# A change to a kernel

A Trainium2 kernel in raw Bass. Each change is traced through the code before it is run; then its result is given, and at the end why.

## The inputs

From the reference program:

~~~python
D_MODEL = 2048
BATCH = 1
SEQ = 512
DEPTH = 1
HEAD_DIM = 64
ATTN_GROUPS = ((128, 1), (512, 4), (2048, 16))
N_ATTN_GROUPS = len(ATTN_GROUPS)
ATTN_HEADS_PER_GROUP = 8
ATTN_HEADS = N_ATTN_GROUPS * ATTN_HEADS_PER_GROUP
ATTN_WIDTH = ATTN_HEADS * HEAD_DIM
ATTN_OUT_WIDTH = ATTN_HEADS_PER_GROUP * HEAD_DIM
ALIBI_MAX_BIAS = 8.0
RWKV_HEADS = 16
RWKV_WIDTH = RWKV_HEADS * HEAD_DIM
DECAY_LORA = 64
ICLR_LORA = 64
GATE_LORA = 160
N_DIRS = 2
N_BRANCHES = 2
RWKV_IN_WIDTH = 3 * RWKV_WIDTH + DECAY_LORA + ICLR_LORA + GATE_LORA
IN_WIDTH = 3 * ATTN_WIDTH + RWKV_IN_WIDTH + N_BRANCHES * D_MODEL
FFN_HIDDEN = -(-8 * D_MODEL // (3 * 256)) * 256
RMS_EPS = 1e-6
GN_EPS = 64e-5
L2_EPS = 1e-12
NEG_INF = -1e30
kernel_name = 'hybrid_dilated_attn_rwkv7_swiglu'
_drawn_inputs = setup_inputs
def setup_inputs(seed: int = 0) -> dict:
    key = jax.random.key(seed)
    ks = jax.random.split(key, 26)
    f32 = jnp.float32
    def nrm(k, shape, scale):
        return jax.random.normal(k, shape, f32) * scale
    L, C = DEPTH, RWKV_WIDTH
    ramp = jnp.linspace(-6.0, -1.0, C, dtype=f32)
    return {
        'x': nrm(ks[0], (BATCH, SEQ, D_MODEL), 1.0),
        'norm1_w': 1.0 + nrm(ks[1], (L, D_MODEL), 0.05),
        'w_in': nrm(ks[2], (L, D_MODEL, IN_WIDTH), D_MODEL ** -0.5),
        'b_gate': nrm(ks[3], (L, N_BRANCHES, D_MODEL), 0.1),
        'q_norm_w': 1.0 + nrm(ks[4], (L, HEAD_DIM), 0.05),
        'k_norm_w': 1.0 + nrm(ks[5], (L, HEAD_DIM), 0.05),
        'shift_mu_prev': jax.random.uniform(ks[6], (L, RWKV_IN_WIDTH), f32, 0.0, 0.5),
        'shift_mu_next': jax.random.uniform(ks[7], (L, RWKV_IN_WIDTH), f32, 0.0, 0.5),
        'decay_w0': ramp + nrm(ks[8], (L, N_DIRS, C), 0.1),
        'decay_w2': nrm(ks[9], (L, N_DIRS, DECAY_LORA, C), 0.5 * DECAY_LORA ** -0.5),
        'iclr_a0': nrm(ks[10], (L, N_DIRS, C), 0.1),
        'iclr_a2': nrm(ks[11], (L, N_DIRS, ICLR_LORA, C), 0.5 * ICLR_LORA ** -0.5),
        'gate_g2': nrm(ks[12], (L, GATE_LORA, C), GATE_LORA ** -0.5),
        'k_k': 0.85 + nrm(ks[13], (L, C), 0.05),
        'k_a': 1.0 + nrm(ks[14], (L, C), 0.05),
        'r_k': nrm(ks[15], (L, RWKV_HEADS, HEAD_DIM), 0.1),
        'ln_x_w': 1.0 + nrm(ks[16], (L, C), 0.05),
        'ln_x_b': nrm(ks[17], (L, C), 0.02),
        'w_branch_attn': nrm(ks[18], (L, ATTN_OUT_WIDTH, D_MODEL), ATTN_OUT_WIDTH ** -0.5),
        'w_branch_rwkv': nrm(ks[19], (L, C, D_MODEL), C ** -0.5),
        'w_out': nrm(ks[20], (L, D_MODEL, D_MODEL), D_MODEL ** -0.5),
        'norm2_w': 1.0 + nrm(ks[21], (L, D_MODEL), 0.05),
        'w_ffn_gate': nrm(ks[22], (L, D_MODEL, FFN_HIDDEN), D_MODEL ** -0.5),
        'w_ffn_up': nrm(ks[23], (L, D_MODEL, FFN_HIDDEN), D_MODEL ** -0.5),
        'w_ffn_down': nrm(ks[24], (L, FFN_HIDDEN, D_MODEL), FFN_HIDDEN ** -0.5),
    }
def setup_inputs(seed=0):
    import zlib
    import numpy as np
    out = dict(_drawn_inputs(seed))
    spreads = {}
    factors = {'b_gate': 4.112,
     'q_norm_w': 8.0,
     'k_norm_w': 8.0,
     'decay_w2': 4.689,
     'iclr_a0': 4.052,
     'k_k': 4.098,
     'k_a': 2.991,
     'ln_x_w': 3.573,
     'ln_x_b': 8.0}
    for name, (base, spread) in spreads.items():
        noise = np.random.default_rng([zlib.crc32(name.encode()), seed]).standard_normal(out[name].shape)
        drawn = base * np.exp(spread * noise) if base else spread * noise
        out[name] = __import__('jax').numpy.asarray(drawn.astype(out[name].dtype))
    for name, factor in factors.items():
        out[name] = (out[name] * factor).astype(out[name].dtype)
    return out
~~~

## The kernel

This version passes the check below. Parts that the changes do not touch are left out, as marked.

~~~python
from contextlib import ExitStack
import numpy as np
import concourse.bass as bass
from concourse import mybir
F32 = mybir.dt.float32
F32R = mybir.dt.float32r
ALU = mybir.AluOpType
ACT = mybir.ActivationFunctionType
AX = mybir.AxisListType
P = 128
SEQ, D_MODEL = 512, 2048
TT = SEQ // P
# ... lines 13 to 16 left out
ATTN_HEADS = 24
# ... lines 18 to 58 left out
def two_faced(nc, ctx, name, shape):
    with nc.sbuf_tensor(name + "_rounded", shape, F32R) as rounded:
        pass
    return rounded, ctx.enter_context(nc.sbuf_tensor(name + "_plain", shape, F32))
def weight_stream(nc, ctx, g, tag=""):
# ... lines 64 to 86 left out
        ins = sp.dma_start(g.w_raw[n.slot][:, at:at + k, :], view)
        ins.then_inc(g.w_landed[n.slot], 16)
        at += k
def split_hi(act, g, n, k, dmas=None):
    act.wait_ge(g.w_landed[n.slot], n.slot_count() if dmas is None else dmas)
    if n.c >= 2:
        act.wait_ge(g.w_used, n.count(2))
    act.copy(g.w_hi[n.slot][:, 0:k, :], g.w_raw[n.slot][:, 0:k, :]).then_inc(g.w_hi_ready, 1)
def split_lo(pool, g, n, k):
# ... lines 96 to 98 left out
    pool.tensor_tensor(g.w_lo[n.slot][:, 0:k, :], g.w_raw[n.slot][:, 0:k, :],
                       g.w_hi[n.slot][:, 0:k, :].bitcast(F32), ALU.subtract).then_inc(g.w_lo_ready, 1)
def products(pe, g, n, ks, bank, hi, lo, start=True, stop=True):
    ins = None
# ... lines 103 to 106 left out
        ins = pe.matmul(bank, wh, hi[:, ka, :], start=False, stop=stop and j == len(ks) - 1)
# ... lines 108 to 163 left out
AHEAD = 4
# ... lines 165 to 223 left out
def phase_scan(nc, g, a, zt, yt, nb, yb):
    w_in = a["w_in"].rearrange("l (k p) n -> (l p) k n", p=P)
    with ExitStack() as ctx:
        sb = lambda n, s, d=F32: ctx.enter_context(nc.sbuf_tensor(n, s, d))
        sem = nc.alloc_semaphore
# ... lines 229 to 231 left out
        with ExitStack() as early:
            early.enter_context(nc.sbuf_tensor("before_y", [P, 9 * CH], F32))
# ... lines 234 to 255 left out
        made, taken_dve, taken_act = sem("scan_made"), sem("scan_taken_dve"), sem("scan_taken_act")
# ... lines 257 to 288 left out
        with nc.Block() as block:
# ... lines 290 to 406 left out
            def _(act):
                def compact(dst, src, sem_taken):
                    act.copy(dst[0:CH, :, :], src[0:CH, :, 0:CH])
                    act.copy(dst[CH:P, :, :], src[CH:P, :, CH:P]).then_inc(sem_taken, 1)
                def spread(dst, src, sem_taken):
                    act.copy(dst[0:CH, :, 0:CH], src[0:CH, :, :])
                    act.copy(dst[CH:P, :, CH:P], src[CH:P, :, :]).then_inc(sem_taken, 1)
                def high(h):
# ... lines 415 to 418 left out
                    act.copy(hi_half(h), raw_half(w_raw, h)).then_inc(hi_ready, 1)
                def take_gate(c):
# ... lines 421 to 423 left out
                    act.copy(gate[c % 2][:, :], gbank[c % 2][:, :]).then_inc(gate_taken, 1)
                act.wait_ge(zeroed, N_ZERO)
                for slot in SLOTS:
# ... lines 427 to 430 left out
                    for name, which in ACT_SLOT:
# ... lines 432 to 440 left out
                        if name == "x1":
                            act.wait_ge(made, PE_AT["x1", n])
                            act.copy(x1[:, :, :], bank[0][:, :, :]).then_inc(taken_act, 1)
# ... lines 444 to 457 left out
                        elif name == "tv":
                            act.wait_ge(made, PE_AT["tv", n])
                            act.copy(v_t[st][:, :, :], bank[4][:, :, :]).then_inc(taken_act, 1)
                        elif name == "exps":
# ... lines 462 to 465 left out
                            act.activation(e_inv[:, :, :], cum[:, :, :], ACT.Exp, scale=DECAY_SCALE).then_inc(taken_act, 1)
# ... lines 467 to 477 left out
                        elif name == "y":
# ... lines 479 to 481 left out
                            act.copy(ordered(y_sb, s), bank[0][:, :, 0:CH]).then_inc(taken_act, 1)
# ... lines 483 to 491 left out
            def _(dve):
# ... lines 493 to 516 left out
                for slot in SLOTS:
# ... lines 518 to 521 left out
                    for name, which in DVE_SLOT:
# ... lines 523 to 549 left out
                        elif name == "decays":
# ... lines 551 to 555 left out
                            dve.tensor_tensor(flat(ex), flat(cum), sw, ALU.subtract).then_inc(taken_dve, 1)
# ... lines 557 to 590 left out
            def _(pe):
# ... lines 592 to 608 left out
                def stage(name, n, s, st):
# ... lines 610 to 642 left out
                    elif name == "tb":
                        before = [x for x in (n - AHEAD - 1, n - AHEAD - 2) if has_stage("state", x)]
                        if n >= 1:
                            pe.wait_ge(taken_act, ACT_AT["tb", n - 1])
                        if before:
                            pe.wait_ge(taken_dve, DVE_AT["state", before[0]])
# ... lines 649 to 689 left out
                def sum_bonus(b, slot, taken):
                    pe.wait_ge(b_chain, 2 * b + 2)
                    pe.wait_ge(gate_taken, min(taken, NGATE))
                    pe.matmul(bonus_bank(slot)[:, 0:HS], g.head_ones[:, :], b_in[:, 0, :], start=True, stop=True).then_inc(b_summed, 1)
# ... lines 694 to 718 left out
A0 = Q0 + 3 * (ATTN_HEADS // 2)
# ... lines 720 to 725 left out
NORMS = [x for x in range(Q0, G0) if (x - Q0) % 3 == 1 or ((x - Q0) % 3 == 0 and x < A0)]
# ... lines 727 to 751 left out
LAST_NORM = max(NORMS)
MIX = ("mix_rate", "mix_k", "mix")
def mix_slot(x):
    return G0 + 3 if x == LAST_NORM else x + 3
def taking(x):
    return "shift" if x < Q0 or A0 <= x < G0 else "take"
def finished(x):
    return "unit" if x in NORMS and x < A0 else taking(x)
def pro_pe(s):
    stages = [("open", s, 4 if s == A0 else 0)]
    if s - 2 in NORMS:
# ... lines 763 to 766 left out
    if n is not None:
        stages.append(("scores", n, 3))
    if m is not None:
# ... lines 770 to 780 left out
def pro_dve(s):
# ... lines 782 to 784 left out
    if s - 2 in NORMS:
        stages.append(("floor", s - 2))
    if unit_in(s) is not None:
        stages.append(("soft", unit_in(s)))
    if s - 2 in NORMS:
        stages.append(("unit", s - 2))
    if unit_in(s - 1) is not None:
        stages.append(("file", unit_in(s - 1)))
    if s - 3 in NORMS and A0 <= s - 3 < LAST_NORM:
# ... lines 794 to 803 left out
    if s == G0 + 3:
        for n in range(8):
            stages.append(("weigh", n))
            if n == 0:
                stages.append(("mix", LAST_NORM))
# ... lines 809 to 811 left out
def pro_act(s):
    stages = []
    n, m = unit_in(s), unit_in(s - 1)
    if n is not None and n % ATT_PER_PAIR == 0:
        stages.append(("by_residue", n // ATT_PER_PAIR))
    if m is not None and m % ATT_PER_PAIR == 0:
        stages += [("take_v0", m // ATT_PER_PAIR), ("take_v12", m // ATT_PER_PAIR)]
    if s - 2 in NORMS:
# ... lines 820 to 824 left out
    if m is not None:
        stages.append(("take_p", m))
    if n is not None:
        stages.append(("exp", n))
    if s - 1 in NORMS:
        stages.append(("square", s - 1))
# ... lines 831 to 845 left out
PE_DONE, DVE_DONE, ACT_DONE = (pro_counts(f) for f in (pro_pe, pro_dve, pro_act))
def phase_project(nc, g, a, zt, oat):
# ... lines 848 to 850 left out
    NH = 2 * N_SLOT
    with ExitStack() as ctx:
        sb = lambda n, s, d=F32: ctx.enter_context(nc.sbuf_tensor(n, s, d))
        ps = lambda n, s: ctx.enter_context(nc.psum_tensor(n, s, F32))
# ... lines 855 to 861 stand in the diff
            rows_a, rows_b = eb("rows_a", [P, P]), eb("rows_b", [P, P])
            with nc.sbuf_tensor("x_tok", [P, TT, D_MODEL], F32) as x_tok:
                pass
            lora = eb("lora", [P, 3, SEQ])
            (w_r, w_w), (a_r, w_a) = (two_faced(nc, early, n, [P, 2, RW]) for n in ("w_w", "w_a"))
            half_hi = eb("half_hi", [P, 2, RW], F32R)
            (g_r, w_gate), (tail_r, w_tail) = (two_faced(nc, early, n, [P, RW]) for n in ("w_gate", "w_tail"))
            g_hi, tail_hi = eb("g_hi", [P, RW], F32R), eb("tail_hi", [P, RW], F32R)
            (xw_r, x_w), (xa_r, x_a), (xt_r, x_tail) = (two_faced(nc, early, n, [P, SEQ]) for n in ("x_w", "x_a", "x_tail"))
# ... lines 871 to 873 left out
        q_sb, k_sb, v_sb = ([sb(f"{n}{i}", [P, SEQ]) for i in range(3)] for n in ("q_sb", "k_sb", "v_sb"))
        q_r, k_r, v_r = (sb(n, [P, SEQ]) for n in ("q_r", "k_r", "v_r"))
        v_tok = [sb(f"v_tok{i}", [P, 7 if i == 0 else 4, P]) for i in range(3)]
        s_sb, p_t = sb("s_sb", [P, 4, 2 * P]), sb("p_t", [P, 8, P])
        p_sb = [sb(f"p_sb{i}", [P, 4, 2 * P]) for i in range(2)]
        u_all = [sb(f"u_all{i}", [P, NP, SEQ]) for i in range(3)]
        negmax = [sb(f"negmax{i}", [P, 4]) for i in range(2)]
        mx_all, dn_all = ([sb(f"{n}{i}", [P, H, 4]) for i in range(3)] for n in ("mx_all", "dn_all"))
        b_mix, k_mix = ([sb(f"{n}{z}", [P, SEQ]) for z in range(2)] for n in ("b_mix", "k_mix"))
        sc_ps, pt_ps = ps("sc_ps", [P, 4, 2 * P]), ps("pt_ps", [P, 8, P])
        pv_ps, heads_ps = ps("pv_ps", [P, SEQ]), ps("heads_ps", [P, SEQ])
# ... lines 885 to 893 left out
        row_banks = (two_banks(sc_ps), two_banks(pt_ps), (pv_ps[:, :], heads_ps[:, :]))
        four_banks = two_banks(sc_ps) + two_banks(pt_ps)
        turn_banks = (pv_ps, heads_ps)
        x_landed = [sem(f"x_landed{t}") for t in range(TT)]
        zeroed, const_ready, norm1_landed, rows_landed = (sem(n) for n in ("zeroed", "const_ready", "norm1_landed", "rows_landed"))
        ssq_ready, ms_ready, rstd_ready, scaled_act, scaled_dve = (sem(n) for n in ("ssq_ready", "ms_ready", "rstd_ready", "scaled_act", "scaled_dve"))
        turned, high_ready, low_ready = (sem(n) for n in ("turned", "h_high_ready", "h_low_ready"))
        par_turned, par_ready = sem("par_turned"), sem("par_ready")
        att_consts, dist_abs, made_masks = sem("att_consts"), sem("dist_abs"), sem("made_masks")
        made, taken_dve, taken_act, chain = sem("pro_made"), sem("pro_taken_dve"), sem("pro_taken_act"), sem("pro_chain")
        w_landed = [sem(f"slab_w_landed{i}") for i in range(RING)]
        hi_ready, lo_ready, w_used = sem("slab_hi_ready"), sem("slab_lo_ready"), sem("slab_w_used")
# ... lines 906 to 911 stand in the diff
        rates_landed, mix_stored = sem("rates_landed"), sem("mix_stored")
        row_loads = []
        def rows(name, src, n):
            at = PARAMS[name][0]
            t, at = (rows_a, at) if at < N_PARAM_A else (rows_b, at - N_PARAM_A)
# ... lines 917 to 941 left out
        def out_of(x):
            return out[(x - Q0) % NOUT]
        def norm_before(x):
            i = NORMS.index(x)
            return NORMS[i - 1] if i else None
        with nc.Block() as block:
            @block.sync
            def _(sp):
# ... lines 950 to 967 left out
                def store(x):
                    if Q0 <= x < N_SLOT:
                        row = slab_rows(x)[1]
                        sp.wait_ge(taken_dve, DVE_DONE[finished(x), x])
                        sp.dma_start(zt[row:row + P, :], out_of(x)[:, :]).then_inc(out_stored[(x - Q0) % NOUT], 16)
# ... lines 973 to 982 left out
                for s in range(N_SLOT + 2):
# ... lines 984 to 994 left out
                    for j in jobs_in(s - 1):
                        sp.wait_ge(taken_act, ACT_DONE["job", j])
                        sp.dma_start(zt[job_row(j):job_row(j) + P, :], lout[:, j % NLOUT, :]).then_inc(l_stored[j % NLOUT], 16)
                    j, at = divmod(s - A0, ATT_PER_PAIR)
                    if s == A0 - 1:
# ... lines 1000 to 1007 left out
                    if 0 <= j and j + 1 < NP:
                        if at == 1:
                            sp.wait_ge(taken_act, ACT_DONE["by_residue", j])
# ... lines 1011 to 1013 left out
                        elif at == 2:
                            sp.wait_ge(made, max(PE_DONE["scores", s - A0 - 1], PE_DONE["turn_v12", j]))
# ... lines 1016 to 1018 left out
                        elif at == 4:
                            sp.wait_ge(made, PE_DONE["scores", s - A0 - 1])
                            load_qk(1, j + 1)
                    weights(2 * s + 5)
                    if s == Q0:
                        sp.wait_ge(taken_act, ACT_DONE["bend", 0])
# ... lines 1025 to 1031 left out
                    if s - 2 in NORMS and s - 2 >= A0:
                        row = ROW_KK + ((s - 2 - A0) // 3) * P
                        sp.wait_ge(taken_dve, DVE_DONE["unit", s - 2])
                        sp.dma_start(zt[row:row + P, :], kk_out[:, :]).then_inc(kk_stored, 16)
                    if s - 1 in NORMS and s - 1 >= A0:
                        p = (s - 1 - A0) // 3
# ... lines 1038 to 1042 left out
                    for x in NORMS:
                        if x < A0 or mix_slot(x) != s:
                            continue
                        p = (x - A0) // 3
                        sp.wait_ge(taken_dve, DVE_DONE["mix", x])
# ... lines 1048 to 1051 left out
                    for j in {G0 + 3: (0, 1), G0 + 4: (2, 3)}.get(s, ()):
                        sp.wait_ge(taken_dve, DVE_DONE["weigh", 3 * j + 2])
# ... lines 1054 to 1058 left out
                sp.wait_ge(kk_stored, 16 * NPAIR)
# ... lines 1060 to 1062 left out
            def _(pool):
                pool.memset(g.ident[:, :], 0.0).then_inc(const_ready, 1)
                pool.memset(g.head_ones[:, :], 1.0).then_inc(const_ready, 1)
                pool.memset(neg_half[:, :], -0.5).then_inc(const_ready, 1)
                pool.memset(g.all_ones[:, :], 1.0).then_inc(const_ready, 1)
                pool.wait_ge(const_ready, 4)
                pool.affine_select(out=g.ident[:, :], in_=g.ident[:, :], compare_op=ALU.not_equal, fill=1.0,
                                   base=0, pattern=[[-1, P]], channel_multiplier=1).then_inc(const_ready, 1)
                pool.affine_select(out=g.head_ones[:, 0:64], in_=g.head_ones[:, 0:64], compare_op=ALU.is_ge,
                                   fill=0.0, base=63, pattern=[[0, 64]], channel_multiplier=-1).then_inc(const_ready, 1)
                pool.affine_select(out=g.head_ones[:, 64:128], in_=g.head_ones[:, 64:128], compare_op=ALU.is_ge,
                                   fill=0.0, base=-64, pattern=[[0, 64]], channel_multiplier=1).then_inc(const_ready, 1)
                attention_consts(pool, g, att_consts)
                for t in range(TT):
                    pool.wait_ge(ms_ready, t + 1)
                    pool.tensor_tensor(rstd[:, t:t + 1], ms[:, t:t + 1], neg_half[:, t:t + 1], ALU.pow).then_inc(rstd_ready, 1)
# ... lines 1079 to 1084 stand in the diff
                        scan_masks(pool, g, made_masks)
            @block.scalar
            def _(act):
                def high(h):
                    if h < NH + PRE_HI:
# ... lines 1090 to 1092 left out
                        act.copy(hi_half(h), raw_half(w_raw, h)).then_inc(hi_ready, 1)
                def square_sum(t):
                    act.wait_ge(x_landed[t], 16)
                    act.activation(junk, x_tok[:, t, :], ACT.Square, accum_out=ssq[:, t:t + 1]).then_inc(ssq_ready, 1)
                    act.wait_ge(ssq_ready, t + 1)
                def scale(t):
                    act.wait_ge(rstd_ready, t + 1)
                    act.activation(x_tok[:, t, 0:D_MODEL // 2], x_tok[:, t, 0:D_MODEL // 2], ACT.Copy, scale=rstd[:, t:t + 1]).then_inc(scaled_act, 1)
                def high_h(k):
# ... lines 1102 to 1104 left out
                    act.activation(g.h_hi[:, k, :], turn_banks[k % 2][:, :], ACT.Copy, scale=param(g, "norm1", k)).then_inc(high_ready, 1)
# ... lines 1106 to 1108 left out
                scale(3)
# ... lines 1110 to 1113 left out
                for s in range(N_SLOT):
                    for name, n in pro_act(s):
                        if name == "by_residue":
# ... lines 1117 to 1119 left out
                            for src, dst in ((q_sb, q_r), (k_sb, k_r), (v_sb, v_r)):
                                ins = act.copy(dst[:, :].rearrange("p (r m) -> p r m", r=16),
                                               src[2][:, :].rearrange("p (m r) -> p r m", r=16))
                            ins.then_inc(taken_act, 1)
                        elif name == "take_v0":
                            act.wait_ge(made, PE_DONE["turn_v0", n])
                            act.copy(v_tok[0][:, :, :], pt_ps[:, 0:7, :]).then_inc(taken_act, 1)
                        elif name == "take_v12":
                            act.wait_ge(made, PE_DONE["turn_v12", n])
                            act.copy(v_tok[1][:, :, :], pt_ps[:, 0:4, :])
                            act.copy(v_tok[2][:, :, :], pt_ps[:, 4:8, :]).then_inc(taken_act, 1)
                        elif name == "root":
                            act.wait_ge(taken_dve, DVE_DONE["floor", n])
                            act.activation(y[:, :], floor[:, :], ACT.Sqrt).then_inc(taken_act, 1)
                        elif name == "high":
                            high(n)
                        elif name == "take_p":
                            act.wait_ge(made, PE_DONE["turn_p", n])
                            nb = 8 if att_unit(n)[1] == 0 else 4
                            act.copy(p_t[:, 0:nb, :], pt_ps[:, 0:nb, :]).then_inc(taken_act, 1)
                        elif name == "exp":
                            j, gr, e = att_unit(n)
                            nk = 2 * P if gr == 0 else P
                            act.wait_ge(taken_dve, DVE_DONE["soft", n])
                            for t in range(4):
                                ins = act.activation(p_sb[n % 2][:, t, 0:nk], s_sb[:, t, 0:nk], ACT.Exp, bias=negmax[n % 2][:, t:t + 1],
                                                     accum_out=dn_all[gr][:, 2 * j + e, t:t + 1])
                            ins.then_inc(taken_act, 1)
                        elif name == "square":
                            act.wait_ge(taken_dve, DVE_DONE[taking(n), n])
                            before = norm_before(n)
# ... lines 1151 to 1157 stand in the diff
                            act.activation(lora[:, 1, :], lora[:, 1, :], ACT.Sigmoid)
                            act.activation(lora[0:32, 2, :], lora[0:32, 2, :], ACT.Sigmoid).then_inc(taken_act, 1)
                        elif name == "round":
                            act.wait_ge(w2_landed, 16 * 8)
                            if n in (2, 3):
                                act.wait_ge(lora_twice, 16 * 7)
                            above, below = slice(0, 64), slice(64, 128)
                            if n == 0:
                                act.copy(w_r[above, :, :], w_w[above, :, :])
                                ins = act.copy(half_hi[below, :, :], w_w[below, :, :])
                            elif n == 1:
                                act.copy(a_r[below, :, :], w_a[below, :, :])
                                ins = act.copy(half_hi[above, :, :], w_a[above, :, :])
                            elif n == 2:
                                act.copy(xw_r[:, :], x_w[:, :])
                                ins = act.copy(xa_r[:, :], x_a[:, :])
                            elif n == 3:
                                act.copy(xg_hi[:, :], lora[:, 1, :])
                                act.copy(xt_r[above, :], x_tail[above, :])
                                ins = act.copy(xt_hi[64:96, :], x_tail[64:96, :])
                            else:
                                act.copy(g_hi[:, :], w_gate[:, :])
                                act.copy(tail_r[0:32, :], w_tail[0:32, :])
                                act.copy(tail_hi[32:64, :], w_tail[32:64, :])
                                ins = act.copy(tail_r[64:96, :], w_tail[64:96, :])
                            ins.then_inc(taken_act, 1)
                        elif name == "job":
# ... lines 1185 to 1189 left out
                            if kind == "g":
                                act.copy(dst, src).then_inc(taken_act, 1)
                            else:
                                act.activation(dst, src, ACT.Sigmoid, bias=param(g, "w0" if kind == "w" else "a0", z * 8 + p)).then_inc(taken_act, 1)
                        elif name == "exp_top":
                            act.wait_ge(taken_dve, DVE_DONE["less_top", n])
                            act.activation(m_row[n], m_row[n], ACT.Exp).then_inc(taken_act, 1)
            @block.vector
            def _(dve):
# ... lines 1199 to 1212 left out
                def scale(t):
# ... lines 1214 to 1216 left out
                def low_h(k):
                    dve.wait_ge(high_ready, k + 1)
                    dve.scalar_tensor_tensor(out=g.h_lo[:, k, :], in0=turn_banks[k % 2][:, :], scalar=param(g, "norm1", k),
                                             in1=g.h_hi[:, k, :].bitcast(F32), op0=ALU.mult, op1=ALU.subtract).then_inc(low_ready, 1)
# ... lines 1221 to 1227 left out
                dve.tensor_copy(param(g, "norm1", 0, KD), heads_ps[:, 0:KD]).then_inc(par_ready, 1)
                scale(0)
                for t in range(1, TT):
                    mean_square(t)
                    scale(t)
# ... lines 1233 to 1242 left out
                for s in range(N_SLOT + 1):
                    for name, n in pro_dve(s):
                        if name in ("shift", "take"):
                            dve.wait_ge(w_used, 2 * n + 2)
                            src, rows = bank[n % 2], P
                            if n >= Q0:
                                o = out_of(n)
                                if n >= Q0 + NOUT:
                                    dve.wait_ge(out_stored[(n - Q0) % NOUT], 16 * ((n - Q0) // NOUT))
                                    if n - NOUT in NORMS:
                                        dve.wait_ge(taken_dve, DVE_DONE["unit" if n - NOUT < A0 else "mix_k", n - NOUT])
                                ti = ((n - A0) % 3) * 8 + (n - A0) // 3
# ... lines 1255 to 1265 left out
                        elif name == "floor":
                            dve.wait_ge(made, PE_DONE["heads", n])
                            before = norm_before(n)
                            if before is not None:
                                dve.wait_ge(taken_dve, DVE_DONE["unit", before])
                            if n < A0:
                                dve.tensor_scalar(floor[:, :], heads_ps[:, :], 1.0 / HEAD_DIM, RMS_EPS, ALU.mult, ALU.add).then_inc(taken_dve, 1)
                            else:
# ... lines 1274 to 1279 stand in the diff
                            if n < A0:
                                w = param(g, ("qn", "kn")[(n - Q0) % 3])
                                dve.scalar_tensor_tensor(out=out_of(n)[:, :], in0=out_of(n)[:, :], scalar=w,
# ... lines 1283 to 1291 stand in the diff
                            p = (n - A0) // 3
                            dve.wait_ge(rates_landed, 32 * (p + 1))
                            if p:
                                dve.wait_ge(mix_stored, 64 * p)
                            for z in range(2):
                                ins = dve.tensor_scalar(k_mix[z][:, :], b_mix[z][:, :], -1.0, param(g, "k_a", p), ALU.add, ALU.mult)
                            ins.then_inc(taken_dve, 1)
                        elif name == "mix_k":
                            dve.wait_ge(taken_dve, max(DVE_DONE["mix_rate", n], DVE_DONE[taking(n), n]))
                            for z in range(2):
                                ins = dve.scalar_tensor_tensor(out=k_mix[z][:, :], in0=k_mix[z][:, :], scalar=1.0, in1=out_of(n)[:, :],
                                                               op0=ALU.add, op1=ALU.mult)
                            ins.then_inc(taken_dve, 1)
                        elif name == "mix":
                            dve.wait_ge(taken_dve, max(DVE_DONE["mix_rate", n], DVE_DONE["unit", n]))
                            for z in range(2):
                                ins = dve.tensor_tensor(b_mix[z][:, :], kk_out[:, :], b_mix[z][:, :], ALU.mult)
                            ins.then_inc(taken_dve, 1)
                        elif name == "low":
                            dve.wait_ge(taken_act, ACT_DONE["round", n])
                            above, below = slice(0, 64), slice(64, 128)
                            less = lambda out, whole, high: dve.tensor_tensor(out, whole, high.bitcast(F32), ALU.subtract)
# ... lines 1314 to 1327 left out
                        elif name == "soft":
# ... lines 1329 to 1331 left out
                            if n >= 1:
                                dve.wait_ge(taken_act, ACT_DONE["exp", n - 1])
# ... lines 1334 to 1360 left out
                        elif name == "less_top":
                            if n == 0:
                                dve.wait_ge(taken_dve, DVE_DONE["rows", 2])
                                link(dve.tensor_tensor(m_top, m_row[0], m_row[1], ALU.max))
                                link(dve.tensor_tensor(m_top, m_top, m_row[2], ALU.max))
                            dve.tensor_tensor(m_row[n], m_row[n], m_top, ALU.subtract).then_inc(taken_dve, 1)
                        elif name == "share":
                            dve.wait_ge(taken_act, ACT_DONE["exp_top", 2])
# ... lines 1369 to 1376 left out
                        elif name == "weigh":
# ... lines 1378 to 1381 left out
                            if gr == 2:
                                link(ins)
                                dve.wait_ge(taken_dve, DVE_DONE["weigh", n - 1])
# ... lines 1385 to 1388 left out
            def _(pe):
                def tile(s, k):
                    h, kk = 2 * s + k // KH, k % KH
                    if k == 0 and s >= 2:
                        pe.wait_ge(taken_dve, DVE_DONE[taking(s - 2), s - 2])
# ... lines 1394 to 1419 left out
                pe.wait_ge(const_ready, 5)
                pe.wait_ge(norm1_landed, 16)
                pe.transpose(heads_ps[:, 0:KD], rows_a[0:KD, :], g.ident[0:KD, 0:KD]).then_inc(par_turned, 1)
# ... lines 1423 to 1429 left out
                pe.wait_ge(low_ready, KD)
                pe.transpose(pv_ps[:, 0:P], rows_a[:, :], g.ident[:, :])
                pe.transpose(pv_ps[:, P:2 * P], rows_b[:, :], g.ident[:, :]).then_inc(par_turned, 1)
                for s in range(1, N_SLOT):
                    k = 0
# ... lines 1435 to 1445 stand in the diff
                            pe.wait_ge(taken_dve, DVE_DONE["low", 4 if kind == "g" else 2])
                            if n >= 2:
                                pe.wait_ge(taken_act, ACT_DONE["job", n - 2])
                            if kind == "g":
# ... lines 1450 to 1457 left out
                        elif name == "scores":
# ... lines 1459 to 1462 left out
                            else:
                                pe.wait_ge(taken_act, ACT_DONE["by_residue", j])
                            if n >= 1:
                                pe.wait_ge(taken_dve, DVE_DONE["soft", n - 1])
                            else:
                                pe.wait_ge(taken_act, ACT_DONE["job", len(LORA_JOBS) - 1])
# ... lines 1469 to 1475 left out
                        elif name == "turn_v0":
                            pe.wait_ge(v_landed, 32 * (n + 1))
                            if n:
                                pe.wait_ge(taken_act, ACT_DONE["take_p", ATT_PER_PAIR * n - 1])
                            for b, st in enumerate(vstarts(0)):
                                ins = pe.transpose(pt_ps[:, b, :], v_sb[0][:, st:st + P], g.ident[:, :])
                        elif name == "turn_v12":
                            pe.wait_ge(taken_act, ACT_DONE["take_v0", n])
# ... lines 1484 to 1486 left out
                        elif name == "turn_p":
                            j, gr, e = att_unit(n)
                            nb = 2 if gr == 0 else 1
                            pe.wait_ge(taken_act, max(ACT_DONE["exp", n],
                                                      ACT_DONE["take_v12", j] if n % ATT_PER_PAIR == 0 else ACT_DONE["take_p", n - 1]))
# ... lines 1492 to 1494 left out
                        elif name == "sum":
                            j, gr, e = att_unit(n)
                            nb = 2 if gr == 0 else 1
                            pe.wait_ge(taken_act, ACT_DONE["take_p", n])
                            if n >= 1:
                                pe.wait_ge(taken_dve, DVE_DONE["file", n - 1])
                            for t in range(4):
                                for b in range(nb):
                                    vi = vstarts(0).index(windows(t) + b * P) if gr == 0 else t
                                    ins = pe.matmul(pv_ps[64 * e:64 * e + 64, t * P:(t + 1) * P], v_tok[gr][:, vi, 64 * e:64 * e + 64],
                                                    p_t[:, t * nb + b, :], start=b == 0, stop=b == nb - 1, skip_group_check=True)
                        elif name == "turn_rows":
                            if n == 0:
                                pe.wait_ge(taken_dve, DVE_DONE["file", N_ATT - 1])
                                pe.wait_ge(taken_act, ACT_DONE["take_p", N_ATT - 1])
# ... lines 1510 to 1512 left out
                        elif name == "spread":
                            j, gr = divmod(n, 3)
                            pe.wait_ge(taken_dve, DVE_DONE["weigh", n - 4] if n >= 4 else DVE_DONE["share", 0])
                            ins = pe.matmul(four_banks[n % 4], g.sel[:, 2 * j:2 * j + 2, :].rearrange("h a b -> h (a b)"), m_row[gr],
                                            start=True, stop=True)
                        if ins is not None:
# ... lines 1519 to 1524 left out
def phase_output(nc, g, a, zt, yt, oat, out):
# ... lines 1526 to 1539 left out
    with ExitStack() as ctx:
        sem = nc.alloc_semaphore
        bank = [ctx.enter_context(nc.psum_tensor(f"f_bank{i}", [P, SEQ], F32)) for i in range(8)]
        hid, plain = two_faced(nc, ctx, "hid", [P, 2 * HB, SEQ])
# ... lines 1544 to 1560 left out
        small, gate_f, t_sb = (g.after_oa[:, i, :] for i in range(1, 4))
        sq = [g.after_oa[:, 4 + i, :] for i in range(2)]
# ... lines 1563 to 1612 left out
        with nc.Block() as block:
# ... lines 1614 to 1691 left out
            def _(pe):
# ... lines 1693 to 1705 left out
                def mean(p):
# ... lines 1707 to 1709 left out
                    pe.matmul(bank[4 + p % 2][:, :], g.head_ones[:, :], wkv(p), start=True, stop=True).then_inc(mean_made, 1)
# ... lines 1711 to 1829 left out
            def _(act):
                def high_branch(m):
# ... lines 1832 to 1836 left out
                    act.copy(branch_tiles(g.w_hi, m), branch_tiles(g.w_raw, m)).then_inc(g.w_hi_ready, 1)
# ... lines 1838 to 1843 left out
                def square(p):
# ... lines 1845 to 1847 left out
                    act.activation(gsq[p % 2], wkv(p), ACT.Square).then_inc(gsq_ready, 1)
# ... lines 1849 to 1852 left out
                def high_merged(m):
                    act.wait_ge(merged_ready, m + 1)
                    act.copy(act_hi[:, m, :], merged[m % 4]).then_inc(mhi_ready, 1)
# ... lines 1856 to 1858 left out
                for k in range(KA):
                    act.copy(g.oa_hi[:, k, :], oa_f[:, k, :]).then_inc(oa_high, 1)
# ... lines 1861 to 1880 left out
                for p in range(NP):
# ... lines 1882 to 1885 left out
                    act.copy(g.or_hi[:, p, :], go[p % 2]).then_inc(ohi_ready, 1)
# ... lines 1887 to 1911 left out
                for k in range(KD):
                    act.wait_ge(turned, k + 1)
                    act.activation(act_hi[:, k, :], bank[k % 4][:, :], ACT.Copy, scale=param(g, "norm2", k)).then_inc(h2hi_ready, 1)
# ... lines 1915 to 1918 left out
                def block_of_hidden(b, last):
# ... lines 1920 to 1922 left out
                    def high_hidden(i):
                        act.wait_ge(hid_ready, b * HB + (i + 1))
                        act.copy(one(hid_hi[:, bass.ds(i, 1), :]), act_f).then_inc(hhi_ready, 1)
# ... lines 1926 to 1943 left out
            def _(pool):
# ... lines 1945 to 1956 left out
                def low_branch(m):
# ... lines 1958 to 1960 left out
                    pool.tensor_tensor(branch_tiles(g.w_lo, m), branch_tiles(g.w_raw, m), branch_tiles(g.w_hi, m).bitcast(F32),
                                       ALU.subtract).then_inc(g.w_lo_ready, 1)
# ... lines 1963 to 1967 left out
                def low_merged(m):
                    pool.wait_ge(mhi_ready, m + 1)
                    pool.tensor_tensor(act_lo[:, m, :], merged[m % 4], act_hi[:, m, :].bitcast(F32), ALU.subtract).then_inc(mlo_ready, 1)
# ... lines 1971 to 1976 left out
                for p in range(NP):
                    low_branch(9 + p)
                    pool.wait_ge(ohi_ready, p + 1)
                    pool.tensor_tensor(g.or_lo[:, p, :], go[p % 2], g.or_hi[:, p, :].bitcast(F32), ALU.subtract).then_inc(olo_ready, 1)
# ... lines 1981 to 2010 left out
            def _(dve):
# ... lines 2012 to 2039 left out
                for k in range(KA):
                    dve.wait_ge(oa_high, k + 1)
                    dve.tensor_tensor(g.oa_lo[:, k, :], oa_f[:, k, :], g.oa_hi[:, k, :].bitcast(F32), ALU.subtract).then_inc(oa_ready, 1)
# ... lines 2043 to 2095 left out
                for k in range(KD):
                    dve.wait_ge(h2hi_ready, k + 1)
                    dve.scalar_tensor_tensor(out=act_lo[:, k, :], in0=bank[k % 4][:, :], scalar=param(g, "norm2", k),
                                             in1=act_hi[:, k, :].bitcast(F32), op0=ALU.mult, op1=ALU.subtract).then_inc(h2lo_ready, 1)
# ... lines 2100 to 2119 left out
                def hidden(b, i):
# ... lines 2121 to 2124 left out
                    dve.tensor_tensor(t_sb, sig, bank[6][:, :], ALU.mult).then_inc(gs_ready, 1)
                    dve.wait_ge(g.w_used, gate_up(b, i, 1).count())
                    dve.wait_ge(gs_ready, b * HB + i + 1)
                    dve.tensor_tensor(t_sb, t_sb, bank[7][:, :], ALU.mult).then_inc(upped, 1)
                    dve.wait_ge(upped, b * HB + i + 1)
                    dve.wait_ge(hlo_ready, b * HB + i)
                    dve.tensor_tensor(act_f, t_sb, r_two, ALU.mult).then_inc(hid_ready, 1)
                    dve.wait_ge(hhi_ready, b * HB + i + 1)
                    dve.tensor_tensor(one(hid_lo[:, bass.ds(i, 1), :]), act_f, one(hid_hi[:, bass.ds(i, 1), :].bitcast(F32)),
                                      ALU.subtract).then_inc(hlo_ready, 1)
# ... lines 2135 to 2148 left out
def build(nc, a, out):
    g = Shared()
    with ExitStack() as ctx:
        zt = nc.dram_tensor("zt", [ROW_END, SEQ], F32, kind="Internal").ap()
        yt = nc.dram_tensor("yt", [2, RW, SEQ], F32, kind="Internal").ap()
        nb = nc.dram_tensor("nb", [4, 2, NQ, P, CH], F32, kind="Internal").ap()
# ... lines 2155 to 2161 stand in the diff
        with ExitStack() as c1:
            g.h_hi = c1.enter_context(nc.sbuf_tensor("h_hi", [P, KD, SEQ], F32R))
            g.h_lo = c1.enter_context(nc.sbuf_tensor("h_lo", [P, KD, SEQ], F32R))
            g.ring_lo, g.ring_raw = two_faced(nc, c1, "ring_w", [P, RING * KH, P])
# ... lines 2166 to 2168 left out
            g.eyes = c1.enter_context(nc.sbuf_tensor("eyes", [P, CH], F32))
            c0 = ctx.enter_context(ExitStack())
            g.dist = c0.enter_context(nc.sbuf_tensor("dist", [P, 5, 2 * P], F32))
            g.sel = c0.enter_context(nc.sbuf_tensor("sel", [ATTN_HPG, ATTN_HPG, HEAD_DIM], F32))
# ... lines 2173 to 2178 stand in the diff
        n_oa = ATTN_HPG * HEAD_DIM // P
        g.oa, g.after_oa = two_faced(nc, ctx, "oa", [P, 2 * n_oa, SEQ])
        g.oa_hi, g.oa_lo = g.oa[:, 0:n_oa, :], g.oa[:, n_oa:2 * n_oa, :]
        orw, g.x2 = two_faced(nc, ctx, "orw", [P, KD, SEQ])
        g.or_hi, g.or_lo = orw[:, 0:NPAIR, :], orw[:, NPAIR:KD, :]
        weight_stream(nc, ctx, g, "_b")
        act, g.act_plain = two_faced(nc, ctx, "act", [P, 2 * KD, SEQ])
# ... lines 2186 to 2205 left out
~~~

## The check

Each version is built for the chip and then run in the instruction-level simulator with its race detector on. The run must end, and the outputs must be finite and agree with the reference within bounds. A version can fail by a data race, a semaphore race, a deadlock, NaN or inf, wrong values, a read of memory that it has not written, or a refusal by the build. The simulator fills memory that was never written with NaN and refuses most reads of bytes that still belong to an earlier tile. The race detector takes semaphore waits and drains, with what follows from them, as order. Queue order serves between TensorE's matmuls and transposes, except in the row-tile case below; on another engine it does not order a compute instruction's write after an earlier compute instruction's read, whatever the distance. It also counts as data races, when nothing orders them, two engines on one PSUM bank and 32-partition quadrant, reads included; two matmuls from different row tiles of one tiling mode into one bank and quadrant; and two Pool instructions in which different Q7 cores both read or both write the same 16 partitions, the cores being counted from each operand's start partition. A wait on an engine's compute instruction covers its earlier compute instructions. Most reads of SBUF or PSUM bytes last written under another tensor's name are refused, padding included.

## Change 1, to the kernel above

~~~diff
--- before.py
+++ after.py
@@ -855,7 +855,10 @@
         sem = nc.alloc_semaphore
         w_lo, w_raw, w_hi = g.ring_lo, g.ring_raw, g.ring_hi
         out = [sb(f"slab_out{i}", [P, SEQ]) for i in range(NOUT)]
-        sq, floor, y, t_sb, kk_out = (sb(n, [P, SEQ]) for n in ("n_sq", "n_floor", "n_y", "n_t", "kk_out"))
+        sq_lo, sq = two_faced(nc, ctx, "n_sq", [P, SEQ])
+        sq_hi = sb("n_sq_hi", [P, SEQ], F32R)
+        floor, y, t_sb = (sb(n, [P, SEQ]) for n in ("n_floor", "n_y", "n_t"))
+        kk_out = t_sb
         with ExitStack() as early:
             eb = lambda n, s, d=F32: early.enter_context(nc.sbuf_tensor(n, s, d))
             lout = eb("lout", [P, NLOUT, SEQ])
@@ -906,6 +909,7 @@
         out_stored = [sem(f"slab_stored{i}") for i in range(NOUT)]
         l_stored = [sem(f"l_stored{i}") for i in range(NLOUT)]
         lora_twice = sem("lora_twice")
+        squared, squares_low = sem("squared"), sem("squares_low")
         w2_landed, kk_stored, oa_stored = sem("w2_landed"), sem("kk_stored"), sem("oa_stored")
         qk_landed = [sem(f"qk_landed{i}") for i in range(3)]
         v_landed = sem("v_landed")
@@ -1079,6 +1083,10 @@
                 for h in range(NH + PRE_LO):
                     pool.wait_ge(hi_ready, h + 1)
                     pool.tensor_tensor(raw_half(w_lo, h), raw_half(w_raw, h), hi_half(h).bitcast(F32), ALU.subtract).then_inc(lo_ready, 1)
+                    x = (h - 5) // 2
+                    if h % 2 and x in NORMS:
+                        pool.wait_ge(taken_act, ACT_DONE["square", x])
+                        pool.tensor_tensor(sq_lo[:, :], sq[:, :], sq_hi[:, :].bitcast(F32), ALU.subtract).then_inc(squares_low, 1)
                     if h == 2 * Q0 + 3:
                         attention_windows(pool, g, att_consts, dist_abs)
                     if h == 2 * Q0 + 5:
@@ -1151,7 +1159,12 @@
                             if before is not None:
                                 act.wait_ge(made, PE_DONE["heads", before])
                             scale_k = param(g, "k_k", (n - A0) // 3) if n >= A0 else 1.0
-                            act.activation(sq[:, :], out_of(n)[:, :], ACT.Square, scale=scale_k).then_inc(taken_act, 1)
+                            if before is None:
+                                act.wait_ge(const_ready, 7)
+                                act.copy(g.head_ones_r[:, :], g.head_ones[:, :])
+                            act.activation(sq[:, :], out_of(n)[:, :], ACT.Square, scale=scale_k).then_inc(squared, 1)
+                            act.wait_ge(squared, NORMS.index(n) + 1)
+                            act.copy(sq_hi[:, :], sq[:, :]).then_inc(taken_act, 1)
                         elif name == "bend":
                             act.wait_ge(taken_dve, DVE_DONE["shift", 2])
                             act.activation(lora[0:64, 0, :], lora[0:64, 0, :], ACT.Tanh)
@@ -1274,6 +1287,9 @@
                                 dve.tensor_scalar(floor[:, :], heads_ps[:, :], L2_EPS * L2_EPS, None, ALU.max).then_inc(taken_dve, 1)
                         elif name == "unit":
                             dve.wait_ge(taken_act, ACT_DONE["root", n])
+                            if n > A0 + 3:
+                                dve.wait_ge(kk_stored, 16 * ((n - A0) // 3))
+                                dve.wait_ge(taken_dve, DVE_DONE["mix", n - 3])
                             rsqrt_newton(link, dve, y[:, :], t_sb[:, :], floor[:, :])
                             link(dve.tensor_tensor(y[:, :], y[:, :], t_sb[:, :], ALU.mult))
                             dve.wait_ge(taken_dve, DVE_DONE[taking(n), n])
@@ -1283,9 +1299,6 @@
                                                          in1=y[:, :], op0=ALU.mult, op1=ALU.mult).then_inc(taken_dve, 1)
                                 continue
                             p = (n - A0) // 3
-                            if p:
-                                dve.wait_ge(kk_stored, 16 * p)
-                                dve.wait_ge(taken_dve, DVE_DONE["mix", n - 3])
                             dve.scalar_tensor_tensor(out=kk_out[:, :], in0=out_of(n)[:, :], scalar=param(g, "k_k", p),
                                                      in1=y[:, :], op0=ALU.mult, op1=ALU.mult).then_inc(taken_dve, 1)
                         elif name == "mix_rate":
@@ -1435,11 +1448,12 @@
                     for name, n, tiles in pro_pe(s):
                         ins = None
                         if name == "heads":
-                            pe.wait_ge(taken_act, ACT_DONE["square", n])
+                            pe.wait_ge(squares_low, NORMS.index(n) + 1)
                             before = norm_before(n)
                             if before is not None:
                                 pe.wait_ge(taken_dve, DVE_DONE["floor", before])
-                            ins = pe.matmul(heads_ps[:, :], g.head_ones[:, :], sq[:, :], start=True, stop=True)
+                            pe.matmul(heads_ps[:, :], g.head_ones_r[:, :], sq_lo[:, :], start=True, stop=False)
+                            ins = pe.matmul(heads_ps[:, :], g.head_ones_r[:, :], sq_hi[:, :], start=False, stop=True)
                         elif name == "job":
                             kind, z, p = LORA_JOBS[n]
                             o, c = two_banks(sc_ps)[n % 2], slice(p * P, (p + 1) * P)
@@ -2155,7 +2169,7 @@
         yb = nc.dram_tensor("yb", [2, HALF, HALF * HALF], F32, kind="Internal").ap()
         sb = lambda n, s, d=F32: ctx.enter_context(nc.sbuf_tensor(n, s, d))
         g.ident = sb("ident", [P, P])
-        g.head_ones = sb("head_ones", [P, P])
+        g.head_ones_r, g.head_ones = two_faced(nc, ctx, "head_ones", [P, P])
         g.all_ones = sb("all_ones", [P, P])
         g.params = sb("params", [P, N_PARAM])
         oat = nc.dram_tensor("oat", [ATTN_HPG * HEAD_DIM // P, P, SEQ], F32, kind="Internal").ap()
@@ -2173,6 +2187,7 @@
             g.slope = c0.enter_context(nc.sbuf_tensor("slope", [P, ROW_BYTES // 2 // (4 * ATTN_HPG), ATTN_HPG], F32))
             with nc.cleanup_on_exit():
                 phase_project(nc, g, a, zt, oat)
+            g.head_ones = g.head_ones_r[:, :].bitcast(F32)
             c0.close()
             with nc.cleanup_on_exit():
                 phase_scan(nc, g, a, zt, yt, nb, yb)
~~~

### Trace

1. The hunks in order.
 - Hunk 1: `sq_lo, sq` become two names for one [128, 512] buffer. `sq_hi` is new in F32R, and `kk_out` becomes `t_sb`.
 - Hunk 2: semaphores `squared` and `squares_low`.
 - Hunk 3: Pool subtracts into `sq_lo` after weight half h = 2x+5.
 - Hunk 4: ACT rounds `head_ones` once, squares into `sq`, and rounds into `sq_hi`.
 - Hunks 5 and 6: the `kk_stored` and `mix` waits of `unit` move ahead of `rsqrt_newton`, under `n > A0 + 3`.
 - Hunk 7: PE runs two F32R matmuls into `heads_ps` after `squares_low`.
 - Hunks 8 and 9: `head_ones` becomes two-faced. After the first phase, the name `g.head_ones` is a bitcast of `head_ones_r`.

2. Space. One [128, 512] fp32 buffer (2 KiB per partition) leaves with `kk_out`, and `sq_hi` adds 2 KiB. `two_faced` frees the rounded face before allocating the plain one, so `n_sq` and `head_ones` keep their sizes. Net growth is zero.

3. Names on the `sq` bytes. For each norm the order is:
 - ACT writes `sq` and waits `squared >= NORMS.index(n) + 1`.
 - ACT reads `sq` into `sq_hi`.
 - Pool reads `sq` and `sq_hi`, then writes `sq_lo`.
 - PE reads `sq_lo` and `sq_hi`.
 
 No reader meets the wrong name, because the next read of `sq` follows a new `Square`. The Pool instruction writes over its own input at equal addresses elementwise. Each core stays on its own 16 partitions. This closes.

4. Is the ACT copy finished reading `sq` before Pool overwrites it? The copy carries `then_inc(taken_act, 1)`, and Pool waits `ACT_DONE["square", x]`. The stage still gives one `taken_act` increment, so `ACT_DONE` does not shift. `squared` gets 1 at the first norm, 2 at the second, and finally len(NORMS), from ACT alone.

5. Reuse of `sq` and `sq_hi`. Before norm n, ACT waits `PE_DONE["heads", before]`, which is met by the increment on the last matmul. That matmul follows PE's wait on `squares_low`, so Pool's read of `sq` and its write of `sq_lo` are also earlier. The first matmul, with `sq_lo`, precedes the counted one, and a wait covers earlier instructions. WAR and WAW are ordered.

6. `head_ones`. Pool increments `const_ready` four times by memset and three times by `affine_select`, 7 in all. ACT's `wait_ge(const_ready, 7)` therefore needs every one. `before is None` holds only at NORMS[0] = Q0, so the rounding runs once. Its copy has no increment of its own. PE reaches it through `squares_low`, Pool's `taken_act` wait, and the later counted ACT copy. Values 0 and 1 survive rounding.

7. Does any reader of the plain `head_ones` name come after the rounding? In the projection the only printed PE reader now uses `head_ones_r`. `sum_bonus` and `mean` slice `g.head_ones[:, :]`, which has been rebound before `phase_scan` to the bitcast of the rounded face, so the name read is the name last written. Their matmuls see F32 on that operand. This closes on `g.head_ones = g.head_ones_r[:, :].bitcast(F32)`.

8. Operands of the new matmuls: both sides are F32R, K = 128, M = 128, N = 512 fp32 outputs, which is one bank. The first has `start=True, stop=False`, and the second `start=False, stop=True`. They are adjacent on PE, so no other clear falls between them. The Trainium skill's PSUM page says a matmul without `first_mm` adds where the bit is set, and the first matmul has just set it. High plus low keeps nearly fp32 accuracy. `floor` of the earlier norm is waited for before the bank is cleared.

9. Pool indices. h odd, x = (h−5)//2. At h = 1 and 3, x is negative and not in NORMS. The first is h = 2·Q0+5. A middle one, x = A0+1, gives h = 2·A0+7. The widths give A0 = Q0 + 36, and eight head pairs of three slabs give G0 = A0 + 24, so the last norm is G0−2 and h = 2·G0+1, below NH = 2·N_SLOT since `weigh` is staged at slot G0+3 inside the slot range. Every norm gets exactly one `squares_low` increment, in NORMS order, which matches PE's `NORMS.index(n) + 1`.

10. Can Pool's new wait close a cycle? At h = 2x+5 Pool has already issued the low part of half 2x+5. PE therefore has the weights for its tiles of slots up to x+2, halves up to 2x+5. `square` x sits in ACT slot x+1 and needs DVE `take` x (`shift` x past A0), which needs `w_used` 2x+2, that is PE slot x. Those halves are all available. PE's `heads` x is staged by `s - 2 in NORMS`, slot x+2, after the square's slot.

11. The other side of the loop. In ACT slot x+1, `root` x−1 waits for `floor` x−1. That waits for `heads` x−1, which waits for Pool at h = 2x+3, and Pool there needs `hi_ready >= 2x+4`. So ACT must have issued `high(2x+3)` before `root` of slot x+1. The stage list for `high` (lines 820 to 824) and the preload are left out. SP's `weights(2 * s + 5)` in slot s points to a lead of about five halves, which would put `high(2x+3)` in slot x or earlier. PE also needs halves 2x+2 and 2x+3 in slot x+1. No cycle appears in the printed lines, though the exact lead is unseen.

12. `kk_out = t_sb`. Who overwrites kk while it is still wanted? `kk_out` of n is read by the SP store and by `mix` n. The next writer is `rsqrt_newton` in `unit` n+3. Norms past A0 are A0+1, A0+4, ..., A0+22. For A0+1 the test `n > A0 + 3` is false and p = 0, with no earlier kk. For A0+4 it is true: `kk_stored >= 16` and `mix` of A0+1. For A0+22: `kk_stored >= 112`, seven stores. Each equals the old `16 * p`. Both waits now precede the scratch write.

13. Do the moved waits hang DVE? `mix` x is in slot x+3 and `unit` x+3 in slot x+5, so the mix is earlier on DVE. The store of kk is in SP slot x+2, needing only `unit` x. For the last norm, `mix` is in slot G0+3 after `unit` in slot G0, and no later `unit` touches `t_sb`. In `unit` itself, the read of `t_sb` by `y*t_sb` is wrapped in `link`, ahead of the write of `kk_out`. `link`'s body is left out, but it is the chained wait that the y dependency itself needs.

14. Weighing. Names, counts, bank use and space close on printed lines. The riskiest new access is Pool's in-place `sq_lo` write over `sq`, closed by `pool.wait_ge(taken_act, ACT_DONE["square", x])` and PE's `squares_low` wait. The remaining risk is the slot lead of `high` against the new Pool wait, which the printed order favours. The forecast is a pass.

Verdict before the run: it passes the check (chance of passing: 77 in 100).

### Result

The version passed the check.

## Why change 1 passed

A near version read memory that it had not written, or went out of bounds:

~~~text
RuntimeError: Attempt to read data for sbuf tensor head_ones_plain (id: 8) accessed memory that's potentially conflicting with
  - head_ones_rounded (line 60, 
~~~

From that version to this one:

~~~diff
--- before.py
+++ after.py
@@ -2188,4 +2188,5 @@
             with nc.cleanup_on_exit():
                 phase_project(nc, g, a, zt, oat)
+            g.head_ones = g.head_ones_r[:, :].bitcast(F32)
             c0.close()
             with nc.cleanup_on_exit():
~~~

The change gives the ones matrix two names for the same bytes. In the projection, the Pool fills `head_ones` under its plain name. At the first norm, `act.copy(g.head_ones_r[:, :], g.head_ones[:, :])` writes those bytes again as `head_ones_rounded`. The later phases still ask for `g.head_ones`: `sum_bonus` in the scan and `mean` in the output phase both use `g.head_ones[:, :]`. The check refuses most reads of bytes last written under another tensor's name.

`g.head_ones = g.head_ones_r[:, :].bitcast(F32)`, placed after `phase_project` and before `phase_scan`, keeps this right. Both later readers then get the rounded tensor, viewed as F32, which is the name last written. Ones and zeros are unchanged by the rounding, so the sums keep their operand.

The near version differs by the absence of that one line. Its message says a read of `head_ones_plain` met memory conflicting with `head_ones_rounded`. The message does not name the reading instruction; the first is likely the scan's `sum_bonus` matmul. The rule comes from the check's description and the message, not from a skill page. A stale name over the same bytes holding the same values would by itself not alter numbers on a chip; that is not run.

The trace in hindsight. Step 7 decided it: it named both later readers, `sum_bonus` and `mean`, and closed them on the rebinding line that the near version lacks. Recounted: `const_ready` reaches 4 + 3 = 7, the last norm is G0 - 2, its Pool half is 2·G0 + 1, and its `kk_stored` wait is 16 · 7 = 112.

Step 14 ranked the in-place `sq_lo` write as riskiest, whereas the near run broke at the shared name of `head_ones`. Step 11 rested on left-out lines for the lead of `high`, and step 13 on the unseen body of `link`. The passing run settles, for the simulator, that neither deadlocks or races.

To carry over. When a constant gets a second name over the same bytes and is rewritten under it, check every later reader, in later phases too, and confirm that the name it uses is the one last written.
